# A change to a kernel

A Trainium2 kernel in Tile for eight cores. Each change is traced through the code before it is run; then its result is given, and at the end why.

## The inputs

From the reference program:

~~~python
D_MODEL = 1024
BATCH = 1
SEQ = 512
DEPTH = 2
CHUNK = 64
EPS = 1e-6
HEAD_DIM = 64
H_A = D_MODEL // (2 * HEAD_DIM)
A_PREV_CHUNKS = 8
MAX_REL_DIST = 256
H_B = D_MODEL // (2 * HEAD_DIM)
H_B_KV = H_B // 4
B_WINDOW = 128
B_PREV_CHUNKS = B_WINDOW // CHUNK
ATTN_PROJ = 3 * H_A * HEAD_DIM + H_B * HEAD_DIM + 2 * H_B_KV * HEAD_DIM
D_INNER = 2 * D_MODEL
SSM_HEAD_DIM = 64
SSM_HEADS = D_INNER // SSM_HEAD_DIM
SSM_GROUPS = 4
SSM_STATE = 128
SSM_CONV = 4
SSD_CHUNK = 64
SSM_CONV_CH = D_INNER + 2 * SSM_GROUPS * SSM_STATE
SSM_PROJ = D_INNER + SSM_CONV_CH + SSM_HEADS
D_FF = ((8 * D_MODEL // 3 + 127) // 128) * 128
FFN_CONV = 3
kernel_name = "chunk_causal_hybrid_attn_ssd_convffn"
_drawn_inputs = setup_float32
def setup_float32(seed: int = 0) -> dict:
    key = jax.random.key(0)
    ks = jax.random.split(key, 24)
    n_even, n_odd = (DEPTH + 1) // 2, DEPTH // 2
    nrm = lambda k, shape, scale: jax.random.normal(k, shape, jnp.float32) * scale
    dt0 = jnp.exp(jax.random.uniform(ks[15], (n_odd, SSM_HEADS), jnp.float32,
                                     np.log(1e-3), np.log(1e-1)))
    return {
        "x": nrm(ks[0], (BATCH, SEQ, D_MODEL), 1.0),
        "norm_mix": 1.0 + nrm(ks[1], (DEPTH, D_MODEL), 0.05),
        "norm_ffn": 1.0 + nrm(ks[2], (DEPTH, D_MODEL), 0.05),
        "attn_w_in": nrm(ks[3], (n_even, D_MODEL, ATTN_PROJ), D_MODEL ** -0.5),
        "attn_w_out": nrm(ks[4], (n_even, (H_A + H_B) * HEAD_DIM, D_MODEL), ((H_A + H_B) * HEAD_DIM) ** -0.5),
        "relpos_table": nrm(ks[5], (n_even, H_A, 2 * MAX_REL_DIST + 1), 0.2),
        "q_norm_a": 1.0 + nrm(ks[6], (n_even, HEAD_DIM), 0.05),
        "k_norm_a": 1.0 + nrm(ks[7], (n_even, HEAD_DIM), 0.05),
        "q_norm_b": 1.0 + nrm(ks[8], (n_even, HEAD_DIM), 0.05),
        "k_norm_b": 1.0 + nrm(ks[9], (n_even, HEAD_DIM), 0.05),
        "sinks": nrm(ks[10], (n_even, H_B), 0.5),
        "ssm_w_in": nrm(ks[11], (n_odd, D_MODEL, SSM_PROJ), D_MODEL ** -0.5),
        "ssm_conv_w": nrm(ks[12], (n_odd, SSM_CONV, SSM_CONV_CH), SSM_CONV ** -0.5),
        "ssm_conv_b": nrm(ks[13], (n_odd, SSM_CONV_CH), 0.02),
        "ssm_dt_bias": dt0 + jnp.log(-jnp.expm1(-dt0)),
        "ssm_a_log": jnp.log(jax.random.uniform(ks[14], (n_odd, SSM_HEADS), jnp.float32, 1.0, 16.0)),
        "ssm_d": 1.0 + nrm(ks[16], (n_odd, SSM_HEADS), 0.1),
        "ssm_norm": 1.0 + nrm(ks[17], (n_odd, D_INNER), 0.05),
        "ssm_w_out": nrm(ks[18], (n_odd, D_INNER, D_MODEL), D_INNER ** -0.5),
        "ffn_w_in": nrm(ks[19], (DEPTH, D_MODEL, 2 * D_FF), D_MODEL ** -0.5),
        "ffn_conv_w": nrm(ks[20], (DEPTH, FFN_CONV, D_FF), FFN_CONV ** -0.5),
        "ffn_conv_b": nrm(ks[21], (DEPTH, D_FF), 0.02),
        "ffn_w_out": nrm(ks[22], (DEPTH, D_FF, D_MODEL), D_FF ** -0.5),
    }
def setup_float32(seed=0):
    import zlib
    import numpy as np
    out = dict(_drawn_inputs(seed))
    spreads = {}
    factors = {'q_norm_a': 8.0,
     'k_norm_a': 8.0,
     'q_norm_b': 5.695,
     'k_norm_b': 4.854,
     'sinks': 3.01,
     'ssm_conv_b': 2.855,
     'ffn_conv_b': 3.706,
     'relpos_table': 3.413}
    for name, (base, spread) in spreads.items():
        noise = np.random.default_rng([zlib.crc32(name.encode()), seed]).standard_normal(out[name].shape)
        drawn = base * np.exp(spread * noise) if base else spread * noise
        out[name] = __import__('jax').numpy.asarray(drawn.astype(out[name].dtype))
    for name, factor in factors.items():
        out[name] = (out[name] * factor).astype(out[name].dtype)
    return out
def setup_inputs():
    return {k: jnp.asarray(v).astype(jnp.bfloat16) for k, v in setup_float32(0).items()}
~~~

## The kernel

This version passes the check below.

~~~python
import numpy as np
import ml_dtypes
from concourse import mybir
import concourse.bass as bass
AX = ("core_a", "core_b", "hbm")
F32 = mybir.dt.float32
FR_ = mybir.dt.float32r
BF = mybir.dt.bfloat16
AF = mybir.ActivationFunctionType
OP = mybir.AluOpType
NEG = -1.0e30
EPS = 1e-6
G8 = [list(range(8))]
S = 512
NB = 2
T = S // NB
NT = T // 128
def input_shard_spec():
    return {
        "attn_w_out": (None, None, AX),
        "relpos_table": (None, AX, None),
        "sinks": (None, AX),
        "ssm_dt_bias": (None, AX),
        "ssm_a_log": (None, AX),
        "ssm_d": (None, AX),
        "ssm_w_out": (None, None, AX),
        "ffn_w_out": (None, None, AX),
    }
def _consts():
    bf = ml_dtypes.bfloat16
    ident = np.eye(128, dtype=np.float32)
    flip = ident[::-1].copy()
    kl = np.arange(128)[:, None]
    c = np.arange(256)[None, :]
    arel = np.abs(c - kl).astype(np.float32)
    mb = np.zeros((128, 256), np.float32)
    mb[64:, 0:64] = NEG
    mb[:64, 192:256] = NEG
    triu = np.where(np.arange(128)[None, :] >= kl, 1.0, 0.0).astype(np.float32)
    gt = (np.arange(128)[None, :] < kl).astype(np.float32)
    blk = np.zeros((128, 128), np.float32)
    blk[:64, :64] = 1.0 / 64
    blk[64:, 64:] = 1.0 / 64
    ones = np.ones((128, 128), np.float32)
    cb = np.concatenate([ident, flip, arel, mb, triu, gt, blk, ones, ones / 128], axis=1).astype(bf)
    cf = np.concatenate([ident, ident[:, 0:1]], axis=1).astype(np.float32)
    slopes = (2.0 ** (-np.arange(1, 9, dtype=np.float32))).reshape(8, 1).astype(np.float32)
    return cb, cf, slopes
def kernel(tc, ins, outs):
    nc = tc.nc
    out = outs[0]
    PE, V, A, GP, SP = nc.tensor, nc.vector, nc.scalar, nc.gpsimd, nc.sync
    pid = SP.partition_id()
    pid4 = pid // 4
    pid2 = pid // 2
    cbn, cfn, sln = _consts()
    cb_d = nc.inline_tensor(cbn, name="cb_d")
    cf_d = nc.inline_tensor(cfn, name="cf_d")
    sl_d = nc.inline_tensor(sln, name="sl_d")
    ext_d = nc.dram_tensor("ext_d", [640], BF)
    A.preload_act_table_set("natural_log_exp_and_others")
    import contextlib
    st = contextlib.ExitStack()
    with st:
        W = st.enter_context(tc.sbuf_pool(name="wts", bufs=1))
        ps = st.enter_context(tc.psum_pool(name="ps", bufs=8))
        wk = st.enter_context(tc.sbuf_pool(name="wk", bufs=2))
        def pt(shape, dt=F32, name="ps"):
            return ps.tile(shape, dt, tag="ps", name=name)
        def mm(o, l, r, start, stop, **kw):
            return PE.matmul(o, l, r, start=start, stop=stop, **kw)
        xin = wk.tile([128, 4, 1024], BF, name="xin", tag="aall")
        xsrc = ins["x"][0].rearrange("(t p) d -> p t d", p=128)
        cb = W.tile([128, 1408], BF, name="cb")
        PR = W.tile([128, 128], BF, name="PR")
        wa = W.tile([128, 8, 384], BF, name="wa")
        awi = ins["attn_w_in"]
        A.dma_start(out=cb[:], in_=cb_d[:, :])
        GP.dma_start(out=PR[0:16, :], in_=ins["norm_mix"].rearrange("l (k p) -> (l k) p", p=128))
        for r, nm, c0 in ((64, "q_norm_a", 0), (64, "q_norm_b", 64), (65, "k_norm_a", 0), (65, "k_norm_b", 64)):
            A.dma_start(out=PR[r:r + 1, c0:c0 + 64], in_=ins[nm][0:1, :])
        GP.dma_start(out=PR[16:32, :], in_=ins["norm_ffn"].rearrange("l (k p) -> (l k) p", p=128))
        GP.dma_start(out=PR[32:48, :], in_=ins["ssm_norm"].rearrange("l (k p) -> (l k) p", p=128))
        SP.dma_start(out=xin[:, 0, :], in_=xsrc[:, 0, :])
        cw = ins["ssm_conv_w"]
        for j, off in enumerate([pid * 64, 1536 + pid * 64, 512 + pid * 64, 2048 + pid4 * 64, 1024 + pid * 64, 2176 + pid4 * 64]):
            SP.dma_start(out=wa[:, :, j * 64:(j + 1) * 64],
                         in_=awi[0, :, bass.ds(off, 64)].rearrange("(k p) c -> p k c", p=128))
            if j in (0, 2, 4):
                SP.dma_start(out=xin[:, j // 2 + 1, :], in_=xsrc[:, j // 2 + 1, :])
        for tap in range(4):
            SP.dma_start(out=PR[48 + 2 * tap:50 + 2 * tap, :], in_=cw[0, tap, bass.ds(pid * 256, 256)].rearrange("(j p) -> j p", p=128))
        SP.dma_start(out=PR[56:60, :], in_=cw[0, :, bass.ds(2048 + pid2 * 128, 128)])
        SP.dma_start(out=PR[60:64, :], in_=cw[0, :, bass.ds(2560 + pid2 * 128, 128)])
        scb = ins["ssm_conv_b"]
        SP.dma_start(out=PR[66:68, :], in_=scb[0, bass.ds(pid * 256, 256)].rearrange("(j p) -> j p", p=128))
        SP.dma_start(out=PR[68:69, :], in_=scb[0:1, bass.ds(2048 + pid2 * 128, 128)])
        SP.dma_start(out=PR[69:70, :], in_=scb[0:1, bass.ds(2560 + pid2 * 128, 128)])
        tab = ins["relpos_table"]
        ext = W.tile([1, 640], BF, name="ext")
        GP.dma_start(out=ext[:, 0:385], in_=tab[0, 0:1, 128:513])
        V.tensor_copy(ext[:, 385:640], ext[:, 384:385].to_broadcast([1, 255]))
        GP.dma_start(out=ext_d[:].unsqueeze(0), in_=ext[:])
        bk = W.tile([128, 512], BF, name="bk")
        toe = bass.AP(ext_d[:].tensor, 1, [[1, 128], [1, 512]])
        GP.dma_start(out=bk[:], in_=toe)
        cf = W.tile([128, 129], F32, name="cf")
        GP.dma_start(out=cf[:], in_=cf_d[:, :])
        snk = W.tile([1, 2], BF, name="snk")
        GP.dma_start(out=snk[:, 0:1], in_=ins["sinks"][0:1, 0:1])
        slp = W.tile([1, 1], F32, name="slp")
        SP.dma_start(out=slp[:], in_=sl_d[bass.ds(pid, 1), :])
        xo = W.tile([128, 4, 128], BF, name="xo")
        SP.dma_start(out=xo[:], in_=ins["x"][0, :, bass.ds(pid * 128, 128)].rearrange("(t p) d -> p t d", p=128))
        wo = W.tile([128, 8, 128], BF, name="wo")
        awo = ins["attn_w_out"]
        SP.dma_start(out=wo[0:64], in_=awo[0, 0:512, :].rearrange("(r p) c -> p r c", p=64))
        SP.dma_start(out=wo[64:128], in_=awo[0, 512:1024, :].rearrange("(r p) c -> p r c", p=64))
        wf = [W.tile([128, 8, 736], BF, name=f"wf{l}") for l in range(2)]
        w2 = [W.tile([128, 8, 3, 128], BF, name=f"w2{l}") for l in range(2)]
        FR = W.tile([8, 354], BF, name="FR")
        fin_, fcw, fcb, fwo = ins["ffn_w_in"], ins["ffn_conv_w"], ins["ffn_conv_b"], ins["ffn_w_out"]
        V.memset(FR[:], 0.0)
        for l in range(2):
            GP.memset(wf[l][:, :, 704:736], 0.0)
            GP.memset(w2[l][96:128], 0.0)
        def load_ffn(l):
            for j in range(2):
                SP.dma_start(out=wf[l][:, :, j * 352:(j + 1) * 352],
                             in_=fin_[l, :, bass.ds(pid * 352 + j * 2816, 352)].rearrange("(k p) c -> p k c", p=128))
            if l == 0:
                SP.dma_start(out=FR[0:6, 0:352], in_=fcw[:, :, bass.ds(pid * 352, 352)].rearrange("l t c -> (l t) c"))
                SP.dma_start(out=FR[6:8, 0:352], in_=fcb[:, bass.ds(pid * 352, 352)])
            src = fwo[l].rearrange("(r q) c -> r q c", r=8)
            SP.dma_start(out=w2[l][:117], in_=src[:, 0:351, :].rearrange("r (p m) c -> p r m c", m=3))
            SP.dma_start(out=w2[l][117:118, :, 0, :], in_=src[:, 351:352, :].rearrange("r p c -> p r c"))
        load_ffn(0)
        ws = W.tile([128, 8, 772], BF, name="ws")
        swi = ins["ssm_w_in"]
        o = 0
        for off, n in ((pid * 256, 256), (2048 + pid * 256, 256), (4096 + pid2 * 128, 128), (4608 + pid2 * 128, 128), (5120 + pid * 4, 4)):
            SP.dma_start(out=ws[:, :, o:o + n], in_=swi[0, :, bass.ds(off, n)].rearrange("(k p) c -> p k c", p=128))
            o += n
        hr = W.tile([1, 3, 4], BF, name="hr")
        for j, nm in enumerate(("ssm_dt_bias", "ssm_a_log", "ssm_d")):
            GP.dma_start(out=hr[:, j, :], in_=ins[nm][0:1, :])
        wso = W.tile([128, 16, 128], BF, name="wso")
        SP.dma_start(out=wso[:], in_=ins["ssm_w_out"][0].rearrange("(k p) c -> p k c", p=128))
        load_ffn(1)
        ident, flip = cb[:, 0:128], cb[:, 128:256]
        arel, maskb, triu, gtm = cb[:, 256:512], cb[:, 512:768], cb[:, 768:896], cb[:, 896:1024]
        blk, ones, ones128 = cb[:, 1024:1152], cb[:, 1152:1280], cb[:, 1280:1408]
        identf, e0 = cf[:, 0:128], cf[:, 128:129]
        pP = pt([128, 128], BF)
        PE.transpose(pP[:, 0:70], PR[0:70, :], ident[0:70, 0:70])
        prm = W.tile([128, 70], F32, name="prm")
        V.tensor_copy(prm[:], pP[:, 0:70])
        g0 = prm[:, 0:8]
        wq = W.tile([128, 1], F32, name="wq")
        V.tensor_scalar(out=wq[:], in0=prm[:, 64:65], scalar1=0.125, scalar2=None, op0=OP.mult)
        wkk = prm[:, 65:66]
        pP2 = pt([128, 4])
        mm(pP2[:, 0:1], ones[0:1, :], snk[:, 0:1], True, True)
        onesf = W.tile([1, 128], F32, name="onesf")
        V.memset(onesf[:], 1.0)
        mm(pP2[:, 1:2], onesf[:], slp[:], True, True)
        ss = W.tile([128, 2], F32, name="ss")
        V.tensor_copy(ss[:], pP2[:, 0:2])
        sinkc = ss[:, 0:1]
        nslope = W.tile([128, 1], F32, name="nslope")
        V.tensor_scalar(out=nslope[:], in0=ss[:, 1:2], scalar1=-1.0, scalar2=None, op0=OP.mult)
        bB = W.tile([128, 256], BF, name="bB")
        V.scalar_tensor_tensor(out=bB[:], in0=arel, scalar=nslope[:], in1=maskb, op0=OP.mult, op1=OP.add)
        V.memset(bk[0:64, 0:64], NEG)
        epsc = W.tile([128, 1], F32, name="epsc")
        V.memset(epsc[:], EPS)
        onec = W.tile([128, 1], F32, name="onec")
        V.memset(onec[:], 1.0)
        def rsq(o_, i_, scale):
            p = o_.shape[0]
            A.activation(o_, i_, AF.Ln, bias=epsc[0:p], scale=scale)
            A.activation(o_, o_, AF.Exp, scale=-0.5)
        xT = wk.tile([128, 8, S], BF, name="xT", tag="aall")
        x0 = W.tile([128, S], F32, name="x0")
        whi = wk.tile([128, 8, 256], BF, name="whi", tag="gat", bufs=3)
        wlo = wk.tile([128, 8, 256], BF, name="wlo", tag="gat", bufs=3)
        for k in range(8):
            V.tensor_scalar(out=whi[:, k, :], in0=wa[:, k, 0:256], scalar1=prm[:, k:k + 1], scalar2=None, op0=OP.mult)
            V.scalar_tensor_tensor(out=wlo[:, k, :], in0=wa[:, k, 0:256], scalar=prm[:, k:k + 1], in1=whi[:, k, :], op0=OP.mult, op1=OP.subtract)
            V.tensor_scalar(out=wa[:, k, 256:384], in0=wa[:, k, 256:384], scalar1=prm[:, k:k + 1], scalar2=None, op0=OP.mult)
        for t in range(4):
            pX = pt([128, 8, 128], BF)
            for k in range(8):
                PE.transpose(pX[:, k, :], xin[:, t, k * 128:(k + 1) * 128], ident)
            if t % 2 == 0:
                A.activation(xT[:, :, t * 128:(t + 1) * 128], pX[:], AF.Copy)
            else:
                V.tensor_copy(xT[:, :, t * 128:(t + 1) * 128], pX[:])
        pX = pt([128, 4, 128], BF)
        for t in range(4):
            PE.transpose(pX[:, t, :], xo[:, t, :], ident)
        A.activation(x0[:], pX[:].rearrange("p a b -> p (a b)"), AF.Copy)
        qn = W.tile([128, 2, S], FR_, name="qn")
        zc = W.tile([128, 1], F32, name="zc")
        V.memset(zc[:], 0.0)
        V.tensor_copy(qn[64:128, 0, :], zc[64:128].to_broadcast([64, S]))
        V.tensor_copy(qn[0:64, 1, :], zc[0:64].to_broadcast([64, S]))
        kn = W.tile([128, S], FR_, name="kn")
        vT = W.tile([128, 4, 128], BF, name="vT")
        xres1 = W.tile([128, S], F32, name="xres1")
        xres = [xres1, x0, xres1]
        def collect(dst, src, pat, b):
            with tc.collective(replica_groups=G8, shared_outs=[dst], sems=1, stream=f"b{b}") as cc:
                (recv,) = cc.sems
                inc = cc.remote_dma_broadcast_einops(dst, src, remote_sem=recv, repeat=pat)
                cc.wait_inc(recv, inc, acquire=[dst])
        def attn_core(b):
            t0 = b * T
            tsl = slice(t0, t0 + T)
            rs, xsq = rstd_of(xT[:, :, tsl], True)
            pqk = pt([128, 2, T])
            for m in range(2):
                for k in range(8):
                    mm(pqk[:, m, :], whi[:, k, m * 128:(m + 1) * 128], xT[:, k, tsl], k == 0, False)
                    mm(pqk[:, m, :], wlo[:, k, m * 128:(m + 1) * 128], xT[:, k, tsl], False, k == 7)
            pv = pt([128, NT + 1, 128])
            for i in range(NT):
                for k in range(8):
                    mm(pv[:, i, :], xT[:, k, t0 + i * 128:t0 + (i + 1) * 128], wa[:, k, 256:384], k == 0, k == 7)
            for i in range(NT):
                for k in range(8):
                    mm(pv[:, NT, i:i + 1], xsq[:, k, i * 128:(i + 1) * 128], ones[:, 0:1], k == 0, k == 7)
            rsc = wk.tile([128, NT], F32, name="rsc")
            rsq(rsc[:], pv[:, NT, 0:NT], 1.0 / 1024)
            V.tensor_tensor(out=vT[:, b * NT:(b + 1) * NT, :], in0=pv[:, 0:NT, :], in1=rsc[:].unsqueeze(2).to_broadcast([128, NT, 128]), op=OP.mult)
            qk = wk.tile([128, 2, T], F32, name="qk", tag="f2", bufs=4)
            V.tensor_tensor(out=qk[:], in0=pqk[:], in1=rs[:].unsqueeze(1).to_broadcast([128, 2, T]), op=OP.mult)
            sqk = wk.tile([128, 2, T], BF, name="sqk")
            A.activation(sqk[:], qk[:], AF.Square)
            pms = pt([128, 2, T])
            mm(pms[:].rearrange("p a b -> p (a b)"), blk, sqk[:].rearrange("p a b -> p (a b)"), True, True)
            rqk = wk.tile([128, 2, T], F32, name="rqk", tag="f2", bufs=4)
            rsq(rqk[:], pms[:], 1.0)
            for h, P in enumerate((slice(0, 64), slice(64, 128))):
                V.scalar_tensor_tensor(out=qn[P, h, tsl], in0=qk[P, 0, :], scalar=wq[P], in1=rqk[P, 0, :], op0=OP.mult, op1=OP.mult)
            V.scalar_tensor_tensor(out=kn[:, tsl], in0=qk[:, 1, :], scalar=wkk, in1=rqk[:, 1, :], op0=OP.mult, op1=OP.mult)
            i0, i1 = b * NT, (b + 1) * NT - 1
            HA, HB = slice(0, 64), slice(64, 128)
            dgA = wk.tile([128, T], BF, name="dgA")
            dgB = wk.tile([128, T], BF, name="dgB")
            for i in range(i0, i1 + 1):
                io = (i - i0) * 128
                n = (i + 1) * 128
                pm = pt([128, 512])
                mm(pm[:, :n], qn[:, 0, i * 128:(i + 1) * 128], kn[:, 0:n], True, False)
                for j in range(i + 1):
                    D = i - j
                    mm(pm[:, j * 128:(j + 1) * 128], bk[:, D * 128:(D + 1) * 128], flip, False, j == i)
                mx = wk.tile([128, 1], F32, name="mx", bufs=4)
                V.reduce_max(mx[:], pm[:, :n], axis=mybir.AxisListType.X)
                V.tensor_scalar(out=dgA[:, io:io + 128], in0=ident, scalar1=mx[:], scalar2=-1.0, op0=OP.mult, op1=OP.mult)
                j0 = max(i - 1, 0)
                n = (i - j0 + 1) * 128
                pm2 = pt([128, 256])
                mm(pm2[:, :n], qn[:, 1, i * 128:(i + 1) * 128], kn[:, j0 * 128:(i + 1) * 128], True, False)
                for j in range(j0, i + 1):
                    D = i - j
                    mm(pm2[:, (j - j0) * 128:(j - j0 + 1) * 128], bB[:, D * 128:(D + 1) * 128], ident, False, j == i)
                mx2 = wk.tile([128, 1], F32, name="mx2", bufs=4)
                V.reduce_max(mx2[:], pm2[:, :n], axis=mybir.AxisListType.X)
                V.tensor_scalar(out=mx2[:], in0=mx2[:], scalar1=sinkc, scalar2=None, op0=OP.max)
                V.tensor_scalar(out=dgB[:, io:io + 128], in0=ident, scalar1=mx2[:], scalar2=-1.0, op0=OP.mult, op1=OP.mult)
            pA = wk.tile([128, 4, T], BF, name="pA")
            pB = wk.tile([128, NT + 1, T], BF, name="pB")
            def scores(j, ilo, ihi, H, bias, bl, dg, dst):
                n = (ihi - ilo + 1) * 128
                q0 = (ilo - i0) * 128
                pS = pt([128, T])
                D = ilo - j
                mm(pS[:, :n], kn[:, j * 128:(j + 1) * 128], qn[:, H, ilo * 128:(ihi + 1) * 128], True, False)
                mm(pS[:, :n], bl, bias[:, D * 128:D * 128 + n], False, False)
                mm(pS[:, :n], ones, dg[:, q0:q0 + n], False, True)
                A.activation(dst[:, q0:q0 + n], pS[:, :n], AF.Exp)
            for j in range(i1 + 1):
                scores(j, max(j, i0), i1, 0, bk, flip, dgA, pA[:, j, :])
            for j in range(max(i0 - 1, 0), i1 + 1):
                scores(j, max(j, i0), min(j + 1, i1), 1, bB, ident, dgB, pB[:, j - i0 + 1, :])
            pes = pt([128, T])
            mm(pes[:], ones, dgB[:], True, True)
            es = wk.tile([128, T], BF, name="es")
            A.activation(es[:], pes[:], AF.Exp, bias=sinkc)
            po = pt([128, 2, T])
            pd = pt([128, 2, T])
            for i in range(i0, i1 + 1):
                q = slice((i - i0) * 128, (i - i0 + 1) * 128)
                j0 = max(i - 1, 0)
                for j in range(i + 1):
                    mm(po[:, 0, q], vT[:, j, :], pA[:, j, q], j == 0, j == i)
                for j in range(j0, i + 1):
                    mm(po[:, 1, q], vT[:, j, :], pB[:, j - i0 + 1, q], j == j0, j == i)
                for j in range(i + 1):
                    mm(pd[:, 0, q], ones, pA[:, j, q], j == 0, j == i)
                for j in range(j0, i + 1):
                    mm(pd[:, 1, q], ones, pB[:, j - i0 + 1, q], j == j0, False)
                mm(pd[:, 1, q], ones128, es[:, q], False, True)
            rec = wk.tile([128, 2, T], F32, name="rec", tag="f2", bufs=4)
            A.activation(rec[:], pd[:], AF.Ln)
            A.activation(rec[:], rec[:], AF.Exp, scale=-1.0)
            ob = wk.tile([128, T], BF, name="ob", tag="xb")
            V.tensor_tensor(out=ob[HA], in0=po[HA, 0, :], in1=rec[HA, 0, :], op=OP.mult)
            V.tensor_tensor(out=ob[HB], in0=po[HB, 1, :], in1=rec[HB, 1, :], op=OP.mult)
            oall = wk.tile([128, 8, T], BF, name="oall", tag="gat", bufs=3)
            collect(oall[:], ob[:], "R p f -> S p R f", b)
            return oall
        def residual(b, psum, prev, nxt):
            tsl = slice(b * T, (b + 1) * T)
            xb = wk.tile([128, T], BF, name="xb")
            V.tensor_tensor(out=xb[:], in0=psum, in1=prev[:, tsl], op=OP.add)
            V.tensor_tensor(out=nxt[:, tsl], in0=psum, in1=prev[:, tsl], op=OP.add)
            xall = wk.tile([128, 8, T], BF, name="xall", tag="gat", bufs=3)
            collect(xall[:], xb[:], "R p f -> S p R f", b)
            return xall
        def attn_out(b, oall):
            p = pt([128, T])
            for r in range(8):
                mm(p[:], wo[:, r, :], oall[:, r, :], r == 0, r == 7)
            return residual(b, p[:], x0, xres[0])
        def rstd_of(xall, both=False):
            xsq = wk.tile([128, 8, T], BF, name="xsq")
            V.tensor_tensor(out=xsq[:, 0:4, :], in0=xall[:, 0:4, :], in1=xall[:, 0:4, :], op=OP.mult)
            A.activation(xsq[:, 4:8, :], xall[:, 4:8, :], AF.Square)
            p = pt([128, T])
            for k in range(8):
                mm(p[:], ones, xsq[:, k, :], k == 0, k == 7)
            rs = wk.tile([128, T], F32, name="rs")
            rsq(rs[:], p[:], 1.0 / 1024)
            return (rs, xsq) if both else rs
        def fold(w, n, gcol):
            for k in range(8):
                V.tensor_scalar(out=w[:, k, 0:n], in0=w[:, k, 0:n], scalar1=prm[:, gcol + k:gcol + k + 1], scalar2=None, op0=OP.mult)
        fw = W.tile([118, 3, 8], F32, name="fw")
        dgF = [W.tile([118, 3, 4, 118], BF, name=f"dgF{l}") for l in range(2)]
        def prep_ffn(l):
            if l == 0:
                pf = pt([118, 3, 8], BF)
                for m in range(3):
                    PE.transpose(pf[:, m, :], FR[0:8, m:m + 352:3], ident[0:8, 0:8])
                V.tensor_copy(fw[:], pf[:])
            fold(wf[l], 704, 16 + 8 * l)
            for m in range(3):
                for tap in range(4):
                    c = 3 * l + tap if tap < 3 else 6 + l
                    V.tensor_scalar(out=dgF[l][:, m, tap, :], in0=ident[0:118, 0:118], scalar1=fw[:, m, c:c + 1], scalar2=0.5, op0=OP.mult, op1=OP.mult)
        gb_ = W.tile([118, 3, S + 2], BF, name="gbuf")
        gbuf = [gb_, gb_]
        GP.memset(gb_[:, :, 0:2], 0.0)
        def ffn_in(l, b, xall):
            t0 = b * T
            rs = rstd_of(xall)
            banks = [pt([118, 2, T]) for _ in range(3)]
            order = [("g", 0), ("g", 1), ("g", 2), ("u", 2), ("u", 0), ("u", 1)]
            for idx, (kind, m) in enumerate(order):
                dst = banks[idx // 2][:, idx % 2, :]
                base = m if kind == "g" else 352 + m
                for k in range(8):
                    mm(dst, wf[l][:, k, base:base + 352:3], xall[:, k, :], k == 0, k == 7)
            rb = rs[0:118].unsqueeze(1)
            V.tensor_tensor(out=gbuf[l][:, 0:2, 2 + t0:2 + t0 + T], in0=banks[0][:], in1=rb.to_broadcast([118, 2, T]), op=OP.mult)
            V.tensor_tensor(out=gbuf[l][:, 2:3, 2 + t0:2 + t0 + T], in0=banks[1][:, 0:1, :], in1=rb, op=OP.mult)
            up = wk.tile([118, 3, T], BF, name="up")
            V.tensor_tensor(out=up[:, 2:3, :], in0=banks[1][:, 1:2, :], in1=rb, op=OP.mult)
            V.tensor_tensor(out=up[:, 0:2, :], in0=banks[2][:], in1=rb.to_broadcast([118, 2, T]), op=OP.mult)
            pc = [pt([118, 2, T]), pt([118, 1, T])]
            act = wk.tile([118, 3, T], BF, name="act")
            for m in range(3):
                d = pc[m // 2][:, m % 2, :]
                for tap in range(3):
                    mm(d, dgF[l][:, m, tap, :], gbuf[l][:, m, t0 + tap:t0 + tap + T], tap == 0, False)
                mm(d, dgF[l][:, m, 3, :], onesT[0:118, :], False, True)
            for h, (m0, m1) in enumerate(((0, 2), (2, 3))):
                n = m1 - m0
                e = wk.tile([118, 2, T], F32, name="e", tag="f2", bufs=4)
                A.activation(e[:, 0:n], pc[h][:], AF.Tanh)
                tt = wk.tile([118, 2, T], F32, name="tt", tag="f2", bufs=4)
                V.tensor_tensor(out=tt[:, 0:n], in0=pc[h][:], in1=up[:, m0:m1], op=OP.mult)
                V.scalar_tensor_tensor(out=act[:, m0:m1], in0=e[:, 0:n], scalar=1.0, in1=tt[:, 0:n], op0=OP.add, op1=OP.mult)
            aall = wk.tile([118, 8, 3 * T], BF, name="aall")
            collect(aall[:], act[:].rearrange("p m t -> p (m t)"), "R p f -> S p R f", b)
            return aall[:].rearrange("p r (m t) -> p r m t", m=3)
        onesT = W.tile([128, T], BF, name="onesT")
        V.memset(onesT[:], 1.0)
        def ffn_out(b, aall, prev, nxt):
            p = pt([128, T])
            for r in range(8):
                for m in range(3):
                    mm(p[:], w2[0][0:118, r, m, :], aall[:, r, m, :], r + m == 0, r == 7 and m == 2)
            return residual(b, p[:], prev, nxt)
        xbuf = W.tile([128, 4, S + 3], BF, name="xbuf")
        GP.memset(xbuf[:, :, 0:3], 0.0)
        state = W.tile([128, 4, 64], F32, name="state")
        dgS = W.tile([128, 4, 5, 128], BF, name="dgS")
        dgD = W.tile([128, 2, 128], BF, name="dgD")
        hb = W.tile([128, 3, 4], F32, name="hb")
        def prep_ssm():
            fold(ws, 772, 8)
            for m in range(4):
                for tap in range(5):
                    col = 66 + m if tap == 4 else ((48 + 2 * tap + m) if m < 2 else (56 + tap if m == 2 else 60 + tap))
                    V.tensor_scalar(out=dgS[:, m, tap, :], in0=ident, scalar1=prm[:, col:col + 1], scalar2=0.5, op0=OP.mult, op1=OP.mult)
            ph = pt([128, 12])
            mm(ph[:], ones[0:1, :], hr[:].rearrange("p j h -> p (j h)"), True, True)
            V.tensor_copy(hb[:].rearrange("p j h -> p (j h)"), ph[:])
            A.activation(hb[:, 1, :], hb[:, 1, :], AF.Exp)
            V.tensor_scalar(out=hb[:, 1, :], in0=hb[:, 1, :], scalar1=-1.0, scalar2=None, op0=OP.mult)
            for t in range(2):
                for u in range(2):
                    P = slice(64 * u, 64 * u + 64)
                    V.tensor_scalar(out=dgD[P, t, :], in0=ident[P], scalar1=hb[P, 2, 2 * t + u:2 * t + u + 1], scalar2=None, op0=OP.mult)
            V.tensor_tensor(out=wso[:], in0=wso[:], in1=prm[:, 32:48].unsqueeze(2).to_broadcast([128, 16, 128]), op=OP.mult)
        def ssm_core(b, xall):
            t0 = b * T
            rs = rstd_of(xall)
            rb2 = rs[:].unsqueeze(1).to_broadcast([128, 2, T])
            pdt = pt([128, NT, 16])
            for c in range(NT):
                cs = slice(c * 128, (c + 1) * 128)
                for k in range(8):
                    mm(pdt[:, c, 0:4], xall[:, k, cs], ws[:, k, 768:772], k == 0, k == 7)
            for c in range(NT):
                cs = slice(c * 128, (c + 1) * 128)
                mm(pdt[:, c, 8:9], rs[:, cs], e0, True, True)
            rsc = wk.tile([128, NT], F32, name="rsc")
            V.tensor_copy(rsc[:], pdt[:, :, 8])
            bx = [pt([128, 2, T]) for _ in range(2)]
            for idx in range(4):
                for k in range(8):
                    mm(bx[idx // 2][:, idx % 2, :], ws[:, k, 256 + idx * 128:384 + idx * 128], xall[:, k, :], k == 0, k == 7)
            for h in range(2):
                V.tensor_tensor(out=xbuf[:, 2 * h:2 * h + 2, 3 + t0:3 + t0 + T], in0=bx[h][:], in1=rb2, op=OP.mult)
            u = wk.tile([128, NT, 4], F32, name="u")
            V.tensor_tensor(out=u[:], in0=pdt[:, :, 0:4], in1=rsc[:].unsqueeze(2).to_broadcast([128, NT, 4]), op=OP.mult)
            V.tensor_tensor(out=u[:], in0=u[:], in1=hb[:, 0, :].unsqueeze(1).to_broadcast([128, NT, 4]), op=OP.add)
            na = wk.tile([128, NT, 4], F32, name="na")
            V.scalar_tensor_tensor(out=na[:], in0=u[:], scalar=-1.0, in1=u[:], op0=OP.mult, op1=OP.min)
            A.activation(na[:], na[:], AF.Exp)
            A.activation(na[:], na[:], AF.Ln, bias=onec[:])
            dt = wk.tile([128, NT, 4], F32, name="dt")
            V.scalar_tensor_tensor(out=dt[:], in0=u[:], scalar=0.0, in1=na[:], op0=OP.max, op1=OP.add)
            dA = wk.tile([128, NT, 4], F32, name="dA")
            V.tensor_tensor(out=dA[:], in0=dt[:], in1=hb[:, 1, :].unsqueeze(1).to_broadcast([128, NT, 4]), op=OP.mult)
            dAb = wk.tile([128, NT, 4], BF, name="dAb")
            V.tensor_copy(dAb[:], dA[:])
            pw = pt([128, NT, 4])
            mm(pw[:].rearrange("p c h -> p (c h)"), gtm, dAb[:].rearrange("p c h -> p (c h)"), True, True)
            wx = wk.tile([128, NT, 4], F32, name="wx")
            A.activation(wx[:], pw[:], AF.Exp)
            dec, eb, ebl = {}, {}, {}
            for c in range(NT):
                cc = b * NT + c
                R = wk.tile([128, 4, 128], BF, name="R")
                for h in range(4):
                    V.tensor_scalar(out=R[:, h, :], in0=triu, scalar1=dA[:, c, h:h + 1], scalar2=None, op0=OP.mult)
                Rf = R[:].rearrange("p h l -> p (h l)")
                pseg = pt([128, 4, 128])
                mm(pseg[:].rearrange("p h l -> p (h l)"), gtm, Rf, True, True)
                dec[c] = wk.tile([128, 4, 128], BF, name="dec")
                A.activation(dec[c][:], pseg[:], AF.Exp)
                if cc > 0:
                    pac = pt([128, 4, 128])
                    mm(pac[:].rearrange("p h l -> p (h l)"), ones, Rf, True, True)
                    eb[c] = wk.tile([128, 4, 128], BF, name="eb")
                    A.activation(eb[c][:], pac[:], AF.Exp)
                    ebl[c] = wk.tile([128, 4], F32, name="ebl")
                    A.activation(ebl[c][:], pac[:, :, 127], AF.Exp)
            cv = [pt([128, 2, T]) for _ in range(2)]
            xa = wk.tile([128, 4, T], BF, name="xa")
            for m in (2, 3, 0, 1):
                d = cv[m // 2][:, m % 2, :]
                for tap in range(4):
                    mm(d, dgS[:, m, tap, :], xbuf[:, m, t0 + tap:t0 + tap + T], tap == 0, False)
                mm(d, dgS[:, m, 4, :], onesT[:], False, True)
            for h in (1, 0):
                th = wk.tile([128, 2, T], F32, name="th", tag="f2", bufs=4)
                A.activation(th[:], cv[h][:], AF.Tanh)
                V.scalar_tensor_tensor(out=xa[:, 2 * h:2 * h + 2, :], in0=th[:], scalar=1.0, in1=cv[h][:], op0=OP.add, op1=OP.mult)
            bz = pt([128, 2, T])
            for idx in range(2):
                for k in range(8):
                    mm(bz[:, idx, :], ws[:, k, idx * 128:(idx + 1) * 128], xall[:, k, :], k == 0, k == 7)
            z = wk.tile([128, 2, T], F32, name="z", tag="f2", bufs=4)
            V.tensor_tensor(out=z[:], in0=bz[:], in1=rb2, op=OP.mult)
            sz = wk.tile([128, 2, T], F32, name="sz", tag="f2", bufs=4)
            A.activation(sz[:], z[:], AF.Tanh, scale=0.5)
            V.scalar_tensor_tensor(out=sz[:], in0=sz[:], scalar=1.0, in1=z[:], op0=OP.add, op1=OP.mult)
            py = pt([128, 2, T])
            for c in range(NT):
                cc = b * NT + c
                cs = slice(c * 128, (c + 1) * 128)
                pcb = pt([128, 128])
                mm(pcb[:], xa[:, 2, cs], xa[:, 3, cs], True, True)
                cbm = wk.tile([128, 128], BF, name="cbm")
                V.tensor_tensor(out=cbm[:], in0=pcb[:], in1=triu, op=OP.mult)
                Gm = wk.tile([128, 4, 128], BF, name="Gm")
                V.tensor_tensor(out=Gm[:], in0=dec[c][:], in1=cbm[:].unsqueeze(1).to_broadcast([128, 4, 128]), op=OP.mult)
                if cc > 0:
                    ce = wk.tile([128, 4, 128], BF, name="ce")
                    V.tensor_tensor(out=ce[:], in0=eb[c][:], in1=xa[:, 3:4, cs].to_broadcast([128, 4, 128]), op=OP.mult)
                pT = pt([128, 3, 128], BF)
                for q, m in enumerate((0, 1, 2)):
                    PE.transpose(pT[:, q, :], xa[:, m, cs], ident)
                bt = wk.tile([128, 128], BF, name="bt")
                A.activation(bt[:], pT[:, 2, :], AF.Copy)
                xd = wk.tile([128, 4, 64], BF, name="xd")
                V.tensor_tensor(out=xd[:], in0=pT[:, 0:2, :].rearrange("p a (h q) -> p (a h) q", h=2), in1=dt[:, c, :].unsqueeze(2).to_broadcast([128, 4, 64]), op=OP.mult)
                if cc > 0:
                    sbf = wk.tile([128, 4, 64], BF, name="sbf")
                    A.activation(sbf[:], state[:], AF.Copy)
                for h in range(4):
                    dst = py[(h % 2) * 64:(h % 2) * 64 + 64, h // 2, cs]
                    mm(dst, xd[:, h, :], Gm[:, h, :], True, False, skip_group_check=True)
                    if cc > 0:
                        mm(dst, sbf[:, h, :], ce[:, h, :], False, False, skip_group_check=True)
                    mm(dst, dgD[:, h // 2, (h % 2) * 64:(h % 2) * 64 + 64], xa[:, h // 2, cs], False, True, skip_group_check=True)
                if cc < 3:
                    xw = wk.tile([128, 4, 64], BF, name="xw")
                    V.tensor_tensor(out=xw[:], in0=xd[:], in1=wx[:, c, :].unsqueeze(2).to_broadcast([128, 4, 64]), op=OP.mult)
                    pst = pt([128, 256])
                    mm(pst[:], bt[:], xw[:].rearrange("p a b -> p (a b)"), True, True)
                    pstv = pst[:].rearrange("p (a b) -> p a b", a=4)
                    if cc == 0:
                        V.tensor_copy(state[:], pstv)
                    else:
                        V.tensor_tensor(out=state[:], in0=state[:], in1=ebl[c][:].unsqueeze(2).to_broadcast([128, 4, 64]), op=OP.mult)
                        V.tensor_tensor(out=state[:], in0=state[:], in1=pstv, op=OP.add)
            yb = wk.tile([128, 2, T], BF, name="yb", tag="sqk")
            V.scalar_tensor_tensor(out=yb[:], in0=py[:], scalar=0.5, in1=sz[:], op0=OP.mult, op1=OP.mult)
            yall = wk.tile([128, 8, 2 * T], BF, name="yall", tag="aall")
            collect(yall[:], yb[:].rearrange("p a b -> p (a b)"), "R p f -> S p R f", b)
            return yall
        def ssm_out(b, yall):
            tsl = slice(b * T, (b + 1) * T)
            yv = yall[:].rearrange("p r (m t) -> p (r m) t", m=2)
            ysq0 = wk.tile([128, 8, T], BF, name="ysq0", tag="xsq")
            ysq1 = wk.tile([128, 8, T], BF, name="ysq1", tag="xsq")
            V.tensor_tensor(out=ysq0[:], in0=yv[:, 0:8, :], in1=yv[:, 0:8, :], op=OP.mult)
            A.activation(ysq1[:], yv[:, 8:16, :], AF.Square)
            pn = [pt([128, 2, T]) for _ in range(2)]
            pg = [pt([128, 2, T]) for _ in range(2)]
            for g in range(4):
                for q in range(4):
                    mm(pg[g // 2][:, g % 2, :], wso[:, 4 * g + q, :], yv[:, 4 * g + q, :], q == 0, q == 3)
            rg = wk.tile([128, 4, T], F32, name="rg", bufs=1)
            for g in range(4):
                for q in range(4):
                    mm(pn[g // 2][:, g % 2, :], ones, (ysq0 if g < 2 else ysq1)[:, (4 * g + q) % 8, :], q == 0, q == 3)
            for h in range(2):
                rsq(rg[:, 2 * h:2 * h + 2, :], pn[h][:], 1.0 / 512)
                V.tensor_tensor(out=rg[:, 2 * h:2 * h + 2, :], in0=rg[:, 2 * h:2 * h + 2, :], in1=pg[h][:], op=OP.mult)
            V.tensor_tensor(out=rg[:, 0:2, :], in0=rg[:, 0:2, :], in1=rg[:, 2:4, :], op=OP.add)
            V.tensor_tensor(out=rg[:, 0, :], in0=rg[:, 0, :], in1=rg[:, 1, :], op=OP.add)
            return residual(b, rg[:, 0, :], xres[1], xres[2])
        def final(b, aall):
            t0 = b * T
            fo = wk.tile([128, NT, 128], BF, name="fo")
            p = pt([128, NT, 128])
            for i in range(NT):
                q = slice(i * 128, (i + 1) * 128)
                for r in range(8):
                    for m in range(3):
                        mm(p[:, i, :], aall[:, r, m, q], w2[1][0:118, r, m, :], r + m == 0, False)
                mm(p[:, i, :], xres[2][:, t0 + i * 128:t0 + (i + 1) * 128], identf, False, True)
            V.tensor_copy(fo[:], p[:])
            fall = wk.tile([128, 8, NT * 128], BF, name="fall", tag="gat", bufs=3)
            collect(fall[:], fo[:].rearrange("p a b -> p (a b)"), "R p f -> S p R f", b)
            for i in range(NT):
                SP.dma_start(out=out[0, t0 + i * 128:t0 + (i + 1) * 128, :].rearrange("p (r f) -> p r f", r=8),
                             in_=fall[:, :, i * 128:(i + 1) * 128])
        B = range(NB)
        o_ = {b: attn_core(b) for b in B}
        prep_ffn(0)
        x_ = {b: attn_out(b, o_[b]) for b in B}
        a_ = {b: ffn_in(0, b, x_[b]) for b in B}
        prep_ssm()
        x_ = {b: ffn_out(b, a_[b], xres[0], xres[1]) for b in B}
        y_ = {b: ssm_core(b, x_[b]) for b in B}
        prep_ffn(1)
        x_ = {b: ssm_out(b, y_[b]) for b in B}
        a_ = {b: ffn_in(1, b, x_[b]) for b in B}
        for b in B:
            final(b, a_[b])
~~~

## The check

Each version is built for the chip and then run in the instruction-level simulator with its race detector on. The run must end, and the outputs must be finite and agree with the reference within bounds. A version can fail by a data race, a semaphore race, a deadlock, NaN or inf, wrong values, a read of memory that it has not written, or a refusal by the build. The simulator fills memory that was never written with NaN and refuses most reads of bytes that still belong to an earlier tile. Tile gives a tile its slot at its first write; tiles of one tag take their slots in the order in which the code first writes them, while other ready work may be reordered; a deadlock over slots is found when the kernel is built.

## Change 1, to the kernel above

~~~diff
--- before.py
+++ after.py
@@ -217,7 +217,7 @@
         def attn_core(b):
             t0 = b * T
             tsl = slice(t0, t0 + T)
-            rs, xsq = rstd_of(xT[:, :, tsl], True)
+            rs, xsq = rstd_rows(xT[:, :, tsl])
             pqk = pt([128, 2, T])
             for m in range(2):
                 for k in range(8):
@@ -230,7 +230,7 @@
             for i in range(NT):
                 for k in range(8):
                     mm(pv[:, NT, i:i + 1], xsq[:, k, i * 128:(i + 1) * 128], ones[:, 0:1], k == 0, k == 7)
-            rsc = wk.tile([128, NT], F32, name="rsc")
+            rsc = wk.tile([128, NT], F32, name="rsca")
             rsq(rsc[:], pv[:, NT, 0:NT], 1.0 / 1024)
             V.tensor_tensor(out=vT[:, b * NT:(b + 1) * NT, :], in0=pv[:, 0:NT, :], in1=rsc[:].unsqueeze(2).to_broadcast([128, NT, 128]), op=OP.mult)
             qk = wk.tile([128, 2, T], F32, name="qk", tag="f2", bufs=4)
@@ -325,16 +325,43 @@
             for r in range(8):
                 mm(p[:], wo[:, r, :], oall[:, r, :], r == 0, r == 7)
             return residual(b, p[:], x0, xres[0])
-        def rstd_of(xall, both=False):
+        def squares(xall):
             xsq = wk.tile([128, 8, T], BF, name="xsq")
             V.tensor_tensor(out=xsq[:, 0:4, :], in0=xall[:, 0:4, :], in1=xall[:, 0:4, :], op=OP.mult)
             A.activation(xsq[:, 4:8, :], xall[:, 4:8, :], AF.Square)
+            return xsq
+        def rstd_rows(xall):
+            xsq = squares(xall)
             p = pt([128, T])
             for k in range(8):
                 mm(p[:], ones, xsq[:, k, :], k == 0, k == 7)
             rs = wk.tile([128, T], F32, name="rs")
             rsq(rs[:], p[:], 1.0 / 1024)
-            return (rs, xsq) if both else rs
+            return rs, xsq
+        mhalf = W.tile([128, 1], F32, name="mhalf")
+        V.memset(mhalf[:], -0.5)
+        onesr = W.tile([128, 128], FR_, name="onesr")
+        identr = W.tile([128, 128], FR_, name="identr")
+        V.tensor_copy(onesr[:], ones)
+        V.tensor_copy(identr[:], identf)
+        def rstd_of(xall):
+            xsq = squares(xall)
+            pc = pt([128, NT])
+            for i in range(NT):
+                for k in range(8):
+                    mm(pc[:, i:i + 1], xsq[:, k, i * 128:(i + 1) * 128], ones[:, 0:1], k == 0, k == 7)
+            ms = wk.tile([128, NT], F32, name="ms")
+            V.tensor_scalar(out=ms[:], in0=pc[:], scalar1=1.0 / 1024, scalar2=EPS, op0=OP.mult, op1=OP.add)
+            rsc = wk.tile([128, NT], F32, name="rsc")
+            GP.tensor_tensor(out=rsc[:], in0=ms[:], in1=mhalf[:].to_broadcast([128, NT]), op=OP.pow)
+            dg = wk.tile([128, NT, 128], FR_, name="dg")
+            for i in range(NT):
+                V.tensor_scalar(out=dg[:, i, :], in0=identf, scalar1=rsc[:, i:i + 1], scalar2=None, op0=OP.mult)
+            pr = pt([128, T])
+            mm(pr[:], onesr[:], dg[:].rearrange("p i t -> p (i t)"), True, True)
+            rs = wk.tile([128, T], F32, name="rs")
+            A.activation(rs[:], pr[:], AF.Copy)
+            return rs, rsc
         def fold(w, n, gcol):
             for k in range(8):
                 V.tensor_scalar(out=w[:, k, 0:n], in0=w[:, k, 0:n], scalar1=prm[:, gcol + k:gcol + k + 1], scalar2=None, op0=OP.mult)
@@ -356,7 +383,7 @@
         GP.memset(gb_[:, :, 0:2], 0.0)
         def ffn_in(l, b, xall):
             t0 = b * T
-            rs = rstd_of(xall)
+            rs, rsc = rstd_of(xall)
             banks = [pt([118, 2, T]) for _ in range(3)]
             order = [("g", 0), ("g", 1), ("g", 2), ("u", 2), ("u", 0), ("u", 1)]
             for idx, (kind, m) in enumerate(order):
@@ -419,18 +446,13 @@
             V.tensor_tensor(out=wso[:], in0=wso[:], in1=prm[:, 32:48].unsqueeze(2).to_broadcast([128, 16, 128]), op=OP.mult)
         def ssm_core(b, xall):
             t0 = b * T
-            rs = rstd_of(xall)
+            rs, rsc = rstd_of(xall)
             rb2 = rs[:].unsqueeze(1).to_broadcast([128, 2, T])
             pdt = pt([128, NT, 16])
             for c in range(NT):
                 cs = slice(c * 128, (c + 1) * 128)
                 for k in range(8):
                     mm(pdt[:, c, 0:4], xall[:, k, cs], ws[:, k, 768:772], k == 0, k == 7)
-            for c in range(NT):
-                cs = slice(c * 128, (c + 1) * 128)
-                mm(pdt[:, c, 8:9], rs[:, cs], e0, True, True)
-            rsc = wk.tile([128, NT], F32, name="rsc")
-            V.tensor_copy(rsc[:], pdt[:, :, 8])
             bx = [pt([128, 2, T]) for _ in range(2)]
             for idx in range(4):
                 for k in range(8):
@@ -532,33 +554,38 @@
                     else:
                         V.tensor_tensor(out=state[:], in0=state[:], in1=ebl[c][:].unsqueeze(2).to_broadcast([128, 4, 64]), op=OP.mult)
                         V.tensor_tensor(out=state[:], in0=state[:], in1=pstv, op=OP.add)
-            yb = wk.tile([128, 2, T], BF, name="yb", tag="sqk")
-            V.scalar_tensor_tensor(out=yb[:], in0=py[:], scalar=0.5, in1=sz[:], op0=OP.mult, op1=OP.mult)
-            yall = wk.tile([128, 8, 2 * T], BF, name="yall", tag="aall")
-            collect(yall[:], yb[:].rearrange("p a b -> p (a b)"), "R p f -> S p R f", b)
+            yf = wk.tile([128, T + NT], F32, name="yf")
+            yb = yf[:, 0:T].bitcast(BF).rearrange("p (a b) -> p a b", a=2)
+            V.scalar_tensor_tensor(out=yb, in0=py[:], scalar=0.5, in1=sz[:], op0=OP.mult, op1=OP.mult)
+            ysq = wk.tile([128, 2, T], BF, name="ysq", tag="sqk")
+            A.activation(ysq[:], yb, AF.Square)
+            pq = pt([128, NT])
+            for i in range(NT):
+                for m in range(2):
+                    mm(pq[:, i:i + 1], ysq[:, m, i * 128:(i + 1) * 128], ones[:, 0:1], m == 0, m == 1)
+            V.tensor_copy(yf[:, T:T + NT], pq[:])
+            yall = wk.tile([128, 8, T + NT], F32, name="yall", tag="aall")
+            collect(yall[:], yf[:], "R p f -> S p R f", b)
             return yall
         def ssm_out(b, yall):
-            tsl = slice(b * T, (b + 1) * T)
-            yv = yall[:].rearrange("p r (m t) -> p (r m) t", m=2)
-            ysq0 = wk.tile([128, 8, T], BF, name="ysq0", tag="xsq")
-            ysq1 = wk.tile([128, 8, T], BF, name="ysq1", tag="xsq")
-            V.tensor_tensor(out=ysq0[:], in0=yv[:, 0:8, :], in1=yv[:, 0:8, :], op=OP.mult)
-            A.activation(ysq1[:], yv[:, 8:16, :], AF.Square)
-            pn = [pt([128, 2, T]) for _ in range(2)]
-            pg = [pt([128, 2, T]) for _ in range(2)]
-            for g in range(4):
-                for q in range(4):
-                    mm(pg[g // 2][:, g % 2, :], wso[:, 4 * g + q, :], yv[:, 4 * g + q, :], q == 0, q == 3)
-            rg = wk.tile([128, 4, T], F32, name="rg", bufs=1)
-            for g in range(4):
-                for q in range(4):
-                    mm(pn[g // 2][:, g % 2, :], ones, (ysq0 if g < 2 else ysq1)[:, (4 * g + q) % 8, :], q == 0, q == 3)
-            for h in range(2):
-                rsq(rg[:, 2 * h:2 * h + 2, :], pn[h][:], 1.0 / 512)
-                V.tensor_tensor(out=rg[:, 2 * h:2 * h + 2, :], in0=rg[:, 2 * h:2 * h + 2, :], in1=pg[h][:], op=OP.mult)
-            V.tensor_tensor(out=rg[:, 0:2, :], in0=rg[:, 0:2, :], in1=rg[:, 2:4, :], op=OP.add)
-            V.tensor_tensor(out=rg[:, 0, :], in0=rg[:, 0, :], in1=rg[:, 1, :], op=OP.add)
-            return residual(b, rg[:, 0, :], xres[1], xres[2])
+            yv = yall[:, :, 0:T].bitcast(BF).rearrange("p r (m t) -> p r m t", m=2)
+            sq = wk.tile([128, 4, NT], F32, name="sq")
+            V.tensor_tensor(out=sq[:], in0=yall[:, 0::2, T:T + NT], in1=yall[:, 1::2, T:T + NT], op=OP.add)
+            V.tensor_scalar(out=sq[:], in0=sq[:], scalar1=1.0 / 512, scalar2=EPS, op0=OP.mult, op1=OP.add)
+            rg = wk.tile([128, 4, NT], F32, name="rg")
+            GP.tensor_tensor(out=rg[:], in0=sq[:], in1=mhalf[:].unsqueeze(1).to_broadcast([128, 4, NT]), op=OP.pow)
+            po = pt([128, NT, 128])
+            for i in range(NT):
+                cs = slice(i * 128, (i + 1) * 128)
+                pg = pt([128, 4, 128])
+                for g in range(4):
+                    for q in range(4):
+                        mm(pg[:, g, :], yv[:, 2 * g + q // 2, q % 2, cs], wso[:, 4 * g + q, :], q == 0, q == 3)
+                sg = wk.tile([128, 4, 128], FR_, name="sg")
+                V.tensor_tensor(out=sg[:], in0=pg[:], in1=rg[:, :, i].unsqueeze(2).to_broadcast([128, 4, 128]), op=OP.mult)
+                for g in range(4):
+                    mm(po[:, i, :], sg[:, g, :], identr[:], g == 0, g == 3)
+            return residual(b, po[:].rearrange("p i t -> p (i t)"), xres[1], xres[2])
         def final(b, aall):
             t0 = b * T
             fo = wk.tile([128, NT, 128], BF, name="fo")
~~~

### Trace

1. The hunks in order.
   - `attn_core` calls `rstd_rows(xT[:, :, tsl])`, and its `rsc` becomes `rsca`, which gives it its own tag.
   - `rstd_of` is split into `squares`, `rstd_rows` (old body) and a new `rstd_of` with PSUM tiles `pc` and `pr`, SBUF tiles `ms`, `rsc`, `dg` and `rs`, and constants `mhalf`, `onesr` and `identr`.
   - `ffn_in` and `ssm_core` unpack a pair. `ssm_core` drops the `e0` matmuls and its copy into `rsc`.
   - The end of `ssm_core` packs bf16 `yb` and fp32 sums into `yf` [128, 258]. `yall` becomes fp32 [128, 8, 258], tag `aall`.
   - `ssm_out` is rewritten: token-major `pg`, scaling by `rg`, then a transposing matmul into `po`.

2. Names. `attn_core` runs only at the bottom (`o_ = {b: attn_core(b) ...}`), after `rstd_rows`, `mhalf`, `onesr` and `identr` exist. `ones` and `identf` are views of `cb` and `cf`, loaded by DMA. `mhalf` gets its `V.memset`, `onesr` and `identr` their `V.tensor_copy`, all before the first call. No remaining line reads the removed `both` result, and `e0` merely becomes unused.

3. `rstd_of`, by hand. `pc[:, i:i+1]` takes lhsT `xsq[:, k, 128 tokens]` and rhs `ones[:, 0:1]`, giving one sum per token on partitions. For i=0, k=0 starts and k=7 stops; i=1 then starts in the same bank. Does that start destroy column 0? The Trainium skill's PSUM page says `first_mm` clears bits and not data, and column 0 receives no further matmul, so its sum stays. `ms` becomes mean + EPS, a positive number, read from PSUM by VectorE, which is allowed.

4. Is `GP.tensor_tensor(... op=OP.pow)` legal? Its operands `ms`, `mhalf` and `rsc` are all in SBUF, so the ban on GpSimd touching PSUM is met. Shapes are [128, 2] against `mhalf[:].to_broadcast([128, NT])`. The skill does not say whether GpSimd has a power ALU operation, and no printed line shows one; this remains a residual risk and not a finding. The base is positive, so no NaN arises, and EPS is included before the power.

5. `dg[:, i, :]` is `identf` times `rsc[:, i:i+1]`, a diagonal with the rstd of token i*128+k at (k, k). `onesr.T @ dg` gives `pr[p, i*128+t] = rsc[t, i]`, the same value on all partitions. The moving operand has 256 columns, the output 1 KiB, one bank. Both operands are FR_ tiles written by VectorE as FR_, matching each other. `rs` is an ACT copy of `pr` to fp32 [128, 256], which the readers `rs[0:118].unsqueeze(1)` and `rb2` expect.

6. `ssm_core` reads `rsc[:].unsqueeze(2)` for `u`. The former `rsc` came from `rs` by a matmul with `e0`, one value per token on partitions; the new `rsc` has the same layout [128, 2]. Could a later use overwrite it? Tag `rsc` has two slots. Trips run ffn b0, b1, ssm b0, b1, then ffn again; a third allocation waits on the readers of the first, which come earlier in code. No circular wait forms, because nothing of an earlier trip needs a later slot.

7. PSUM slots: eight, one per bank. In `ffn_in` the first writes go `pc`, `pr`, then three banks; `pc` is released after `ms`, `pr` after `rs`. In `ssm_core`, `py` lives across the chunk loop, and `pq` comes after all of its chunk tiles. In `ssm_out` the order is `pg` (i=0), `po`, `pg` (i=1), and `po` needs only `sg` from the already written `pg`. At most a few are held at once, so slots recycle.

8. `yf`. `yf[:, 0:T].bitcast(BF)` is 256 fp32 words = 512 bf16, arranged (2, 256), all written by the `scalar_tensor_tensor`. Columns 256 and 257 are written by the copy of `pq`. So all 1032 bytes are written before `collect`. Could bf16 pairs read as fp32 look like NaN? The high half carries the fp32 exponent, and a finite bf16 has no all-ones exponent. It closes.

9. `pq[:, i]` sums `ysq[:, m, i]` over m=0,1, the core's 256 channels, with start at m=0 and stop at m=1. `collect` moves [128, 258] into `yall` [128, 8, 258] with fp32 on both sides, and the pattern is unchanged. `yall` takes 8256 bytes; the largest `aall` tile is 8·768·2 = 12288, so the slot does not grow.

10. `ssm_out` indices. `yv` is (p, r, m, t). For g=0, q=0..3 picks (r,m) = (0,0),(0,1),(1,0),(1,1); for g=3, (6,0) to (7,1). That equals index 4g+q of the old `(r m)` flattening and matches `wso[:, 4g+q, :]`. `sq` adds ranks 0::2 and 1::2, so group g takes ranks 2g and 2g+1, 512 channels, divided by 512. `sq` and `rg` are [128 tokens, 4, 2].

11. `pg[:, g, :]` = yv.T @ wso is [128 tokens, 128 outputs], and four groups fill 2048 bytes, exactly one bank. `sg` scales by `rg[:, g, i]` per token partition, with a single PSUM input. `sg[:, g, :].T @ identr` gives [output, token], summed over g in `po[:, i, :]`. Group i=0 stops before i=1 starts, and the matmuls between them are in other banks. `residual` receives [128, 256] feature-major, as `xres[1]` is laid out.

12. Space. `W` sums to about 101.2 KB: `wf` 23552, `w2` 12288, `ws` 12352, `wa` 6144, `dgF` 5664, `dgS` 5120 and the rest. `wk` before is about 98.3 KB plus under 1 KB of small tiles. The change adds `yf` 2112, `sg` 4096, `dg` 2048, `onesr` and `identr` 1024 and some small tiles, and removes 4096 of `rg`, a net of about 5.6 KB. The total is near 206,100 of about 212,800 bytes, leaving more than 5 KiB.

13. Weighing. Removed blocks (`ysq0`, `ysq1`, `pn`) take only their own dependencies with them, and Tile derives the semaphores of the new tiles from their accesses. The riskiest new access is the fp32 view over bf16 halves in `yf` and `yall`, closed by the byte count of step 8 and the index match of step 10. What stays open is the acceptance of `pow` on GpSimd and of the bitcasts on sliced views. No printed line leads to a failure, so the forecast is a pass.

Verdict before the run: it passes the check (chance of passing: 82 in 100).

### Result

The version passed the check.

## Why change 1 passed

A near version produced NaN or inf:

~~~text
concourse.bass_interp.WorkerFailure: Worker process crashed during simulation: 2 (exit code 1), 4 (exit code 1), 5 (exit code 1), 6 (exit code 1)
Worker 2 raised bass_rust.NonfiniteError: yf_1338 has 1 nan elements, 0.0015140503875968993%
(The other workers' errors are in this exception's `raised`, and on stderr.)
~~~

From that version to this one:

~~~diff
--- before.py
+++ after.py
@@ -566,5 +566,5 @@
             V.tensor_copy(yf[:, T:T + NT], pq[:])
             yall = wk.tile([128, 8, T + NT], F32, name="yall", tag="aall")
-            collect(yall[:].bitcast(BF), yf[:].bitcast(BF), "R p f -> S p R f", b)
+            collect(yall[:], yf[:], "R p f -> S p R f", b)
             return yall
         def ssm_out(b, yall):
~~~

The risky spot is a tile holding two kinds of data. `yf` has 256 fp32 words packed from 512 bf16 values, then two genuine fp32 sums from `V.tensor_copy(yf[:, T:T + NT], pq[:])`. Whichever dtype the broadcast names, part of the tile is read as something it is not.

This version sends `collect(yall[:], yf[:], ...)` as fp32. A packed word takes its exponent from its upper bf16, and a finite bf16 never has an all-ones exponent, so the word is finite. The sums are ordinary fp32.

The near version sent `yf[:].bitcast(BF)`. That splits each sum, and its lower 16 bits are mantissa bits that can form any bf16 pattern, NaN included. The message agrees: 1 element at 0.00151405% means 66048 elements, which is 128 × 516, the bf16 view; the fp32 view has 128 × 258 = 33024. The element is not named, so its being the lower half of a sum is likely rather than printed. With 256 such halves per core and call, and an all-ones exponent in about 1 of 256 random patterns, one NaN is plausible.

The rule comes from the message: the simulator checks the source for non-finite values in the dtype of its view. The bytes of `yf` are the same in both versions. How the near version behaves on a chip was not run.

The trace in hindsight. The forecast was right. Step 8 decided it: it asked whether packed bf16 pairs read as fp32 could look like NaN and closed that with the upper half's exponent, the property that the near version's view lacks. Step 13 named the same access as the riskiest.



Step 4 and step 13 rested on an open guess that GpSimd accepts `op=OP.pow`, and step 13 also on the builder accepting bitcasts of sliced views. The pass settles both for the build and the simulator, not for a chip.

To carry over. When a change packs bf16 data and fp32 statistics into one tile for a broadcast, check that every element is finite in the dtype of the view that is sent. Finite bf16 pairs are finite as fp32, but the lower half of an fp32 value can be NaN as bf16.
